# A change to a kernel

A Trainium2 kernel in Tile for eight cores. Each change is traced through the code before it is run; then its result is given, and at the end why.

## The inputs

From the reference program:

~~~python
D_MODEL = 1024
BATCH = 1
SEQ = 2048
DEPTH = 1
N_MIXERS = 4
EPS = 1e-6
CONV_WIDTH = 31
HGRN_EXPAND = 128
HGRN_HEADS = D_MODEL // HGRN_EXPAND
HGRN_CHUNK = 64
POOL_WINDOWS = (2, 4, 8, 16)
POOL_GROUPS = len(POOL_WINDOWS)
POOL_DIM = D_MODEL // POOL_GROUPS
SB_HEADS = 16
SB_HEAD_DIM = D_MODEL // SB_HEADS
SB_BLOCK = 128
MOE_GROUPS = 4
MOE_EXPERTS_PER_GROUP = 8
MOE_EXPERTS = MOE_GROUPS * MOE_EXPERTS_PER_GROUP
MOE_TOP_K = 2
MOE_HIDDEN = D_MODEL // 2
MOE_BLOCK = 128
kernel_name = "hybrid_interleaved_conv_hgrn2_pool_stickbreak_hmoe"
_drawn_inputs = setup_float32
def setup_float32(seed: int = 0) -> dict:
    key = jax.random.key(0)
    ks = iter(jax.random.split(key, 40))
    def nrm(shape, scale):
        return jax.random.normal(next(ks), shape, jnp.float32) * scale
    D = D_MODEL
    NA, NB, NC, ND = (_n_layers_of(m) for m in range(N_MIXERS))
    inv = D ** -0.5
    E, F = MOE_EXPERTS, MOE_HIDDEN
    return {
        "x": nrm((BATCH, SEQ, D), 1.0),
        "c": nrm((BATCH, D), 1.0),
        "ada_w": nrm((DEPTH, D, 6 * D), 0.5 * inv),
        "ada_b": nrm((DEPTH, 6 * D), 0.02),
        "norm_mix_g": 1.0 + nrm((DEPTH, D), 0.05),
        "norm_ffn_g": 1.0 + nrm((DEPTH, D), 0.05),
        "final_g": 1.0 + nrm((D,), 0.05),
        "conv_w_in": nrm((NA, D, 2 * D), inv),
        "conv_b_in": nrm((NA, 2 * D), 0.02),
        "conv_w_dw": nrm((NA, CONV_WIDTH, D), CONV_WIDTH ** -0.5),
        "conv_b_dw": nrm((NA, D), 0.02),
        "conv_ln_g": 1.0 + nrm((NA, D), 0.05),
        "conv_ln_b": nrm((NA, D), 0.02),
        "conv_w_out": nrm((NA, D, D), inv),
        "hgrn_w_in": nrm((NB, D, 4 * D), inv),
        "hgrn_lb_logits": nrm((DEPTH, D), 0.5),
        "hgrn_norm_g": 1.0 + nrm((NB, D), 0.05),
        "hgrn_w_out": nrm((NB, D, D), inv),
        "pool_w": nrm((NC, POOL_GROUPS, POOL_DIM, POOL_DIM), POOL_DIM ** -0.5),
        "pool_b": nrm((NC, D), 0.02),
        "pool_scale": 1.0 + nrm((NC, D), 0.1),
        "sb_w_qkv": nrm((ND, D, 3 * D), inv),
        "sb_w_out": nrm((ND, D, D), inv),
        "moe_w_rg": nrm((DEPTH, D, MOE_GROUPS), inv),
        "moe_b_rg": nrm((DEPTH, MOE_GROUPS), 0.01),
        "moe_w_re": nrm((DEPTH, D, E), inv),
        "moe_b_re": nrm((DEPTH, E), 0.01),
        "moe_w_gate": nrm((DEPTH, E, D, F), inv),
        "moe_w_up": nrm((DEPTH, E, D, F), inv),
        "moe_w_down": nrm((DEPTH, E, F, D), F ** -0.5),
    }
def setup_float32(seed=0):
    import zlib
    import numpy as np
    out = dict(_drawn_inputs(seed))
    spreads = {}
    factors = {'ada_b': 2.886,
     'norm_mix_g': 4.592,
     'norm_ffn_g': 3.051,
     'conv_b_in': 8.0,
     'conv_b_dw': 7.935,
     'conv_ln_g': 4.365,
     'conv_ln_b': 8.0,
     'moe_b_rg': 8.0,
     'moe_b_re': 8.0}
    for name, (base, spread) in spreads.items():
        noise = np.random.default_rng([zlib.crc32(name.encode()), seed]).standard_normal(out[name].shape)
        drawn = base * np.exp(spread * noise) if base else spread * noise
        out[name] = __import__('jax').numpy.asarray(drawn.astype(out[name].dtype))
    for name, factor in factors.items():
        out[name] = (out[name] * factor).astype(out[name].dtype)
    return out
def setup_inputs():
    return {k: jnp.asarray(v).astype(jnp.bfloat16) for k, v in setup_float32(0).items()}
~~~

## The kernel

This version passes the check below. Parts that the changes do not touch are left out, as marked.

~~~python
import numpy as np
from concourse import mybir
import concourse.bass as bass
from concourse.libnrt import PhysicalAddress, get_dma_mask_from_physical, logical_to_physical_core_id
BF = mybir.dt.bfloat16
F32 = mybir.dt.float32
F16 = mybir.dt.float16
I32 = mybir.dt.int32
U32 = mybir.dt.uint32
AX = ("core_a", "core_b", "hbm")
ALU = mybir.AluOpType
AF = mybir.ActivationFunctionType
GROUP = [list(range(8))]
EPS = 1e-6
NEG = -1e30
def input_shard_spec():
    return {"ada_w": (None, None, AX)}
def kernel(tc, ins, outs):
    nc = tc.nc
    out = outs[0]
    V, S, G, T = nc.vector, nc.scalar, nc.gpsimd, nc.tensor
    pid = nc.partition_id()
    tab = np.zeros((8, 128, 2), np.float32)
    for r in range(8):
        tab[r, :, 0] = r
        tab[r, :, 1] = 1.0 if r else 0.0
    tab_d = nc.inline_tensor(tab)
    id_d = nc.inline_tensor(np.eye(128, dtype=np.float32))
    tri_d = nc.inline_tensor(np.triu(np.ones((128, 128), np.float32), 1))
    hbuf = nc.dram_tensor("hbuf", [2048, 1024], BF)
    ybuf = nc.dram_tensor("ybuf", [2048, 1024], BF)
    rbuf = nc.dram_tensor("rbuf", [2048, 1024], BF)
    ubuf = nc.dram_tensor("ubuf", [1024, 292], F16)
    keep = tc.sbuf_pool(name="keep", bufs=1)
    kp = keep.__enter__()
    def kt(shape, dt, name):
        return kp.tile(shape, dt, name=name)
    pidt = kt([128, 2], F32, "pidt")
    id32 = kt([128, 128], F32, "id32")
    id16 = kt([128, 128], F16, "id16")
    idb = kt([128, 128], BF, "idb")
    tri16 = kt([128, 128], F16, "tri16")
    tri32 = kt([128, 128], F32, "tri32")
    ones32 = kt([128, 128], F32, "ones32")
    ones16 = kt([128, 128], F16, "ones16")
    onesb = kt([128, 128], BF, "onesb")
    nc.scalar.dma_start(out=id32[:], in_=id_d[:, :])
    V.tensor_copy(id16[:], id32[:])
    V.tensor_copy(idb[:], id32[:])
    V.memset(ones32[:], 1.0)
    V.memset(ones16[:], 1.0)
    V.memset(onesb[:], 1.0)
    tiny = kt([1, 8], F32, "tiny")
    V.memset(tiny[:], 0.0)
    S.activation(tiny[:], tiny[:], AF.Sigmoid)
    mhalf = kt([128, 4], F32, "mhalf")
    V.memset(mhalf[:], -0.5)
    def rsqrt(ap):
        G.tensor_tensor(ap, ap, mhalf[:, 0:ap.shape[-1]], ALU.pow)
    W = []
    for g in range(4):
        W.append([None, None, None])
    for g in range(2):
        W[g] = [kt([128, 8, 512], BF, f"wg{g}"), kt([128, 8, 512], BF, f"wu{g}"), kt([128, 4, 1024], BF, f"wd{g}")]
    wr = kt([128, 8, 36], BF, "wr")
    br = kt([1, 36], BF, "br")
    xo = kt([128, 2, 1024], BF, "xo")
    A2b = kt([128, 1024], F32, "A2b")
    B2b = kt([128, 1024], F32, "B2b")
    modT = kt([128, 48], F32, "modT")
    VT = kt([128, 128], F32, "VT")
    A2 = kt([128, 8], F32, "A2")
    wr32 = kt([128, 8, 36], F32, "wr32")
    wrA = kt([128, 8, 36], F32, "wrA")
    br32 = kt([1, 36], F32, "br32")
    browb = kt([128, 36], F32, "browb")
    SL = [kt([128, 512], F16, f"sl{i}") for i in range(2)]
    ysb = [kt([128, 1024], BF, f"ysb{i}") for i in range(6)]
    zz = kt([128, 512], BF, "zz")
    bcol = kt([128, 5, 8], F32, "bcol")
    bhi = kt([128, 5, 8], F16, "bhi")
# ... lines 82 to 84 left out
    wob = r1p.tile([128, 8, 1024], BF, name="wob")
    wo = wob[:].bitcast(F16)
    yT = r1p.tile([128, 8, 256], F16, name="yT")
    r2 = tc.sbuf_pool(name="r2", bufs=1, side="right")
    r2p = r2.__enter__()
    win = r2p.tile([128, 8, 2048], BF, name="win")
    hT = r2p.tile([128, 8, 289], F16, name="hT")
    U = r2p.tile([128, 8, 292], F16, name="U")
    U4 = r2p.tile([128, 8, 4, 284], F16, name="U4")
    wdT = r2p.tile([128, 8, 32], BF, name="wdT")
    wS = r2p.tile([128, 4, 8, 8], BF, name="wS")
    i4 = r2p.tile([128, 32], BF, name="i4")
    g1h = r2p.tile([128, 1024], F16, name="g1h")
    D = r2p.tile([128, 8, 4, 8, 32], BF, name="D")
# ... lines 99 to 102 left out
    ada = cp.tile([128, 8, 768], BF, name="ada")
    vrow = cp.tile([128, 128], BF, name="vrow")
    xh = cp.tile([32, 1024], BF, name="xh")
    wdr = cp.tile([31, 1024], BF, name="wdr")
# ... lines 107 to 114 left out
    def load_vec(n, q):
        ap = ins[n]
        src = ap[:] if len(ap.shape) == 1 else ap[0, :]
        cnt = dict(vecs)[n]
        q.dma_start(out=vrow[off[n]:off[n] + cnt, :], in_=src.rearrange("(k p) -> k p", p=128))
    crow = cp.tile([8, 128], BF, name="crow")
    hoff = ((pid + 7) % 8) * 256 + 224
    def load_ada(h):
        nc.sync.dma_start(out=ada[:, 4 * h:4 * h + 4, :],
                          in_=ins["ada_w"][0, 512 * h:512 * h + 512, :].rearrange("(k p) f -> p k f", p=128))
    nc.sync.dma_start(out=crow[:], in_=ins["c"][0, :].rearrange("(k p) -> k p", p=128))
    load_ada(0)
    nc.sync.dma_start(out=xo[:], in_=ins["x"][0, bass.ds(pid * 256, 256), :].rearrange("(i p) f -> p i f", p=128))
    nc.sync.dma_start(out=xh[:], in_=ins["x"][0, bass.ds(hoff, 32), :])
    load_ada(1)
    nc.scalar.dma_start(out=pidt[:], in_=tab_d[bass.ds(pid, 1), :, :].rearrange("a p c -> p (a c)"))
# ... lines 131 to 136 left out
    def load_win(c):
        for half in range(2):
            c0 = half * 1024 + c * 256
            nc.sync.dma_start(out=win[:, :, c0:c0 + 256], in_=w_in[:, c0:c0 + 256].rearrange("(k p) f -> p k f", p=128))
    load_win(0)
    def load_w(g, n):
        src = ins[("moe_w_gate", "moe_w_up", "moe_w_down")[n]]
        nc.sync.dma_start(out=W[g][n][:], in_=src[0, bass.ds(pid + g * 8, 1), :, :].rearrange("a (k p) f -> p (a k) f", p=128))
    def rowcast(halves, items):
        for n, dst in items:
            for h in range(2):
                for kk in range(4):
                    k = 4 * h + kk
                    for x, src in enumerate((bhi, blo)):
                        T.matmul(halves[h][:, kk * 128:(kk + 1) * 128], src[:, n, k:k + 1].to_broadcast([128, 128]), id16[:],
                                 start=(x == 0), stop=(x == 1))
                S.activation(dst[:, h * 512:(h + 1) * 512], halves[h], AF.Copy)
    with tc.psum_pool(name="psA", bufs=1) as pp:
        pm = pp.tile([128, 2, 512], F32, name="pm")
        pcv = pp.tile([128, 256], BF, name="pcv")
        T.transpose(pcv[:, 128:136], crow[:], idb[0:8, 0:8])
        cT = cp.tile([128, 8], F32, name="cT")
        V.tensor_copy(cT[:], pcv[:, 128:136])
        sg = cp.tile([128, 8], F32, name="csg")
        S.activation(sg[:], cT[:], AF.Sigmoid)
        cs = cp.tile([128, 8], F32, name="cs")
        V.tensor_tensor(cs[:], cT[:], sg[:], ALU.mult)
        chl = cp.tile([128, 8, 2], F16, name="chl")
# ... lines 165 to 171 left out
        mymod = cp.tile([128, 6], F32, name="mymod")
        V.tensor_reduce(mymod[:], pm[:, :, 0:12].rearrange("p h (t n) -> p t h n", n=2), mybir.AxisListType.XY, ALU.add)
        amod = cp.tile([128, 8, 6], F32, name="amod")
        V.tensor_copy(win[0:1, 0, 256:262], mymod[0:1, :])
        for c in range(1, 4):
            load_win(c)
        nc.sync.dma_start(out=wob[:], in_=ins["conv_w_out"][0].rearrange("(k p) f -> p k f", p=128))
        nc.sync.dma_start(out=wr[:, :, 0:4], in_=ins["moe_w_rg"][0].rearrange("(k p) f -> p k f", p=128))
        nc.sync.dma_start(out=wr[:, :, 4:36], in_=ins["moe_w_re"][0].rearrange("(k p) f -> p k f", p=128))
        nc.sync.dma_start(out=br[:, 0:4], in_=ins["moe_b_rg"][:, :])
        nc.sync.dma_start(out=br[:, 4:36], in_=ins["moe_b_re"][:, :])
        pw = pp.tile([128, 8, 32], BF, name="pwd")
        for k in range(8):
# ... lines 185 to 187 left out
        ss = cp.tile([128, 3], F32, name="ss")
        V.memset(ss[:], 1.0)
        jk = cp.tile([128, 1024], BF, name="jkp")
# ... lines 191 to 193 left out
        rs = cp.tile([128, 3], F32, name="rs")
        V.tensor_scalar(rs[:], ss[:], 1.0 / 1024, EPS, ALU.mult, ALU.add)
        rsqrt(rs[:])
        xs = cp.tile([128, 3, 1024], F16, name="xs")
        V.tensor_scalar(xs[:, 0, :], xo[:, 0, :], rs[:, 0:1], None, ALU.mult)
        S.activation(xs[:, 1, :], xo[:, 1, :], AF.Copy, scale=rs[:, 1:2])
        V.tensor_scalar(xs[0:32, 2, :], xh[:], rs[0:32, 2:3], None, ALU.mult)
        for t_ in [zz] + SL + ysb:
            tc.keep_in_program_order(V.memset(t_[:], 0.0))
        px = [pp.tile([128, 2, 512], F16, name=f"px{kk}") for kk in range(4)]
# ... lines 204 to 217 left out
        A1 = cp.tile([128, 8], F32, name="A1")
        V.scalar_tensor_tensor(A1[:], sc1, 1.0, VT[:, off["norm_mix_g"]:off["norm_mix_g"] + 8], ALU.add, ALU.mult)
        V.tensor_copy(hT[:, :, 288], sh1)
        for k in range(8):
            if k in (1, 4, 6):
                S.activation(hT[:, k, 0:288], px[k // 2][:, k % 2, 0:288], AF.Copy, scale=A1[:, k:k + 1])
            else:
                V.tensor_scalar(hT[:, k, 0:288], px[k // 2][:, k % 2, 0:288], A1[:, k:k + 1], None, ALU.mult)
        V.scalar_tensor_tensor(A2[:], sc2, 1.0, VT[:, off["norm_ffn_g"]:off["norm_ffn_g"] + 8], ALU.add, ALU.mult)
# ... lines 227 to 239 left out
        for k in range(8):
            (V if k in (0, 1, 3) else G).tensor_tensor(
                D[:, k], i4[:, None, None, :].to_broadcast([128, 4, 8, 32]), wS[:, :, k, :, None].to_broadcast([128, 4, 8, 32]), ALU.mult)
    r3.__exit__(None, None, None)
    r4 = tc.sbuf_pool(name="r4", bufs=1, side="right")
    r4p = r4.__enter__()
    y16 = r4p.tile([128, 8, 256], F16, name="y16")
    ysq = r4p.tile([128, 8, 256], BF, name="ysq")
    rl = r4p.tile([128, 2, 2, 128], F16, name="rl")
    st = r4p.tile([128, 4, 2], F32, name="st")
    z16 = r4p.tile([128, 128], F16, name="z16")
# ... lines 251 to 255 left out
    Y = [ppc.tile([128, 2, 256], F32, name=f"Y{i}") for i in range(4)]
# ... lines 257 to 260 left out
    def conv(u):
        for m_ in range(8):
            for i in range(4):
                T.matmul(units[u][32 * i:32 * i + 32, :], D[:, u, i, m_, :], U4[:, u, i, 4 * m_:4 * m_ + 256],
                         start=(m_ == 0), stop=(m_ == 7), tile_position=(0, 32 * i))
        V.tensor_scalar(y16[:, u, :], units[u], bdw[:, u:u + 1], None, ALU.add)
        S.activation(ysq[:, u, :], units[u], AF.Square, bias=bdw[:, u:u + 1])
    with tc.psum_pool(name="psB", bufs=2) as pp:
        for ct in range(8):
            pa = pp.tile([128, 289], F32, name="pa")
            pg = pp.tile([128, 289], F32, name="pg")
# ... lines 272 to 274 left out
            bb = wk2.tile([128, 2], F32, name="bb")
            V.tensor_tensor(bb[:, 1:2], pg[:, 288:289], bin_[:, 8 + ct:9 + ct], ALU.add)
            sgt = wk2.tile([128, 288], F32, name="sgt")
# ... lines 278 to 280 left out
            V.tensor_scalar(U[:, ct, 0:32], U[:, ct, 0:32], pidt[:, 1:2], None, ALU.mult)
            nc.sync.dma_start(out=ubuf[ct * 128:ct * 128 + 128, :], in_=U[:, ct, :])
            if ct in (1, 3, 5, 6, 7):
                c0 = ct - 1 if ct < 6 else ct
                for s_ in range(4):
                    q = G if ct < 6 else (nc.sync, nc.scalar)[s_ % 2]
                    q.dma_start(out=U4[32 * s_:32 * s_ + 32, c0:ct + 1, :, :].rearrange("c k i x -> c (k i) x"),
                                      in_=ubuf[c0 * 128:ct * 128 + 128, s_ + 2:s_ + 286].rearrange("(k c) x -> c k x", c=32))
# ... lines 289 to 295 left out
    V.tensor_copy(W[0][0][0:1, 0, 0:8], U4[0:1, 7, 0, 0:8])
    tc.keep_in_program_order(V.memset(zz[0:1, 0:8], 0.0))
    for n in range(8):
        nc.sync.dma_start(out=ybuf[256 * n:256 * n + 256, :].rearrange("(p c) (h f) -> p (c h) f", p=128, h=2),
                          in_=zz[:, None, :].to_broadcast([128, 4, 512]))
    for g, n in ((0, 0), (0, 1), (0, 2), (1, 0), (1, 1)):
        load_w(g, n)
    with tc.psum_pool(name="psD", bufs=1) as pp:
        pst = pp.tile([128, 4], F32, name="pst")
        plt = pp.tile([128, 2, 2, 128], F32, name="pln")
        RC = [pp.tile([128, 512], F32, name=f"rc{i}") for i in range(2)]
        T.matmul(pst[:], z16[:], ones16[:, 0:4], start=True, stop=False)
        def stats(u):
            for t in range(2):
                for x, (src, one) in enumerate(((y16, ones16), (ysq, onesb))):
                    T.matmul(pst[:, 2 * x + t:2 * x + t + 1], src[:, u, t * 128:(t + 1) * 128], one[:, 0:1], start=False,
                             stop=(u == 7 and x == 1 and t == 1))
# ... lines 313 to 318 left out
        tc.keep_in_program_order(V.tensor_copy(br32[:], br[:]))
        tc.keep_in_program_order(V.tensor_tensor(wrA[:], wr32[:], A2[:, :, None].to_broadcast([128, 8, 36]), ALU.mult))
        T.matmul(RC[0][:, 0:36], ones32[0:1, :], br32[:], start=True, stop=False)
        for k in range(8):
            T.matmul(RC[0][:, 0:36], bcol[:, 2, k:k + 1].to_broadcast([128, 128]), wr32[:, k, :], start=False, stop=(k == 7))
        tc.keep_in_program_order(V.tensor_copy(browb[:], RC[0][:, 0:36]))
        for u in range(6, 8):
# ... lines 326 to 337 left out
        for t in range(2):
            dl = wk2.tile([128, 2, 128], F32, name="dl")
# ... lines 340 to 345 left out
        for t in range(2):
            c = slice(128 * t, 128 * t + 128)
            zc = wk2.tile([128, 8, 128], F16, name="zc")
            tc.keep_in_program_order(V.tensor_tensor(zc[:], y16[:, :, c], rl[:, t, 0:1, :].to_broadcast([128, 8, 128]), ALU.mult))
            tc.keep_in_program_order(V.tensor_tensor(zc[:], zc[:], rl[:, t, 1:2, :].to_broadcast([128, 8, 128]), ALU.add))
            for u in range(8):
                S.activation(yT[:, u, c], zc[:, u, :], AF.Silu, scale=lng[:, u:u + 1], bias=lnb[:, u:u + 1])
# ... lines 353 to 358 left out
    x2 = lp.tile([128, 2, 1024], F32, name="x2")
    hi = lp.tile([128, 2, 1024], BF, name="hi")
    for g in range(2, 4):
        W[g] = [lp.tile([128, 8, 512], BF, name=f"wg{g}"), lp.tile([128, 8, 512], BF, name=f"wu{g}"), lp.tile([128, 4, 1024], BF, name=f"wd{g}")]
# ... lines 363 to 372 left out
    g2h, fgb = lp.tile([128, 1024], F16, name="g2h"), A2b
    junk2 = wk.tile([128, 1024], BF, name="junk2")
    gp = wk.tile([128, 2, 8], F32, name="gp")
    V.memset(gp[:], NEG)
    V.memset(route[:], 0.0)
    with tc.psum_pool(name="psE", bufs=1) as pp, \
            tc.collective(replica_groups=GROUP, shared_outs=[hbuf[:, :], aroute[:]], sems=2) as cc:
        po = [[pp.tile([128, 512], F32, name=f"po{i}{n}") for n in range(2)] for i in range(2)]
        s2s = [wk.tile([128, 1], F32, name="s2") for _ in range(2)]
        def normed(i):
            h2 = wk.tile([128, 1024], F32, name="h2")
            for n in range(2):
                c = slice(n * 512, (n + 1) * 512)
                tc.keep_in_program_order(V.scalar_tensor_tensor(h2[:, c], po[i][n][:], s2s[i][:], A2b[:, c], ALU.mult, ALU.mult))
                tc.keep_in_program_order(V.tensor_tensor(hi[:, i, c], h2[:, c], B2b[:, c], ALU.add))
        def spread(i, q):
            cc.remote_dma_broadcast_einops(hbuf[:, :].rearrange("(x R p) f -> x p R f", R=8, p=64)[2 * i + q], hi[64 * q:64 * q + 64, i, :],
                                           remote_sem=cc.sems[0], repeat="R p f -> S p R f")
# ... lines 391 to 396 left out
        hlT = [wk.tile([128, 8, 128], F32, name="hlT") for _ in range(2)]
        plx = pp.tile([128, 72], F32, name="pl")
        pl = [plx[:, 36 * i:36 * i + 36] for i in range(2)]
        for i in range(2):
            sq = wk.tile([128, 2], F32, name="sq")
            V.tensor_copy(x2[:, i, 0:512], po[i][0][:])
            S.activation(junk2[:, 0:512], po[i][0][:], AF.Square, accum_out=sq[:, 0:1])
            S.activation(x2[:, i, 512:1024], po[i][1][:], AF.Copy)
            S.activation(junk2[:, 0:512], po[i][1][:], AF.Square, accum_out=sq[:, 1:2])
            s2 = s2s[i]
            V.tensor_tensor(s2[:], sq[:, 0:1], sq[:, 1:2], ALU.add)
            V.tensor_scalar(s2[:], s2[:], 1.0 / 1024, EPS, ALU.mult, ALU.add)
            rsqrt(s2[:])
            for n in range(2):
                pt = pp.tile([128, 4, 128], F32, name=f"pt{(2 * i + n) % 3}")
                for k in range(4):
                    T.transpose(pt[:, k, :], x2[:, i, (4 * n + k) * 128:(4 * n + k + 1) * 128], id32[:])
                if n:
                    V.tensor_copy(hlT[i][:, 4:8], pt[:])
                else:
                    S.activation(hlT[i][:, 0:4], pt[:], AF.Copy)
            if i == 0:
                normed(0)
                spread(0, 0)
            for k in range(8):
                T.matmul(pl[i], hlT[i][:, k, :], wrA[:, k, :], start=(k == 0), stop=(k == 7))
        L = wk.tile([128, 2, 36], F32, name="L")
        for i in range(2):
            V.scalar_tensor_tensor(L[:, i, :], pl[i], s2s[i][:], browb[:], ALU.mult, ALU.add)
        V.tensor_copy(gp[:, :, 0:4], L[:, :, 0:4])
        gm = wk.tile([128, 2, 8], F32, name="gm")
        gi = wk.tile([128, 2, 8], U32, name="gi")
        for i in range(2):
            V.max(gm[:, i, :], gp[:, i, :])
        for i in range(2):
            V.max_index(gi[:, i, :], gm[:, i, :], gp[:, i, :])
        V.tensor_copy(route[:, :, 0], gi[:, :, 0])
        oh = wk.tile([128, 2, 4], F32, name="oh")
        V.tensor_tensor(oh[:], iota4[:, None, 0:4].to_broadcast([128, 2, 4]), route[:, :, 0:1].to_broadcast([128, 2, 4]), ALU.is_equal)
        ing4 = wk.tile([128, 2, 4, 8], F32, name="ing4")
        V.tensor_tensor(ing4[:], L[:, :, 4:36].rearrange("p i (g e) -> p i g e", g=4), oh[:, :, :, None].to_broadcast([128, 2, 4, 8]), ALU.mult)
        ing = wk.tile([128, 2, 8], F32, name="ing")
        V.tensor_reduce(ing[:], ing4[:].rearrange("p i g e -> p i e g"), mybir.AxisListType.X, ALU.add)
        v8 = wk.tile([128, 2, 8], F32, name="v8")
        i8 = wk.tile([128, 2, 8], U32, name="i8")
        for i in range(2):
            V.max(v8[:, i, :], ing[:, i, :])
        for i in range(2):
            V.max_index(i8[:, i, :], v8[:, i, :], ing[:, i, :])
        V.tensor_copy(route[:, :, 1:3], i8[:, :, 0:2])
        cc.remote_dma_broadcast_einops(aroute[:].rearrange("p r i f -> p r (i f)"), route[:].rearrange("p i f -> p (i f)"),
                                       remote_sem=cc.sems[1], repeat="R p f -> S p R f")
        tc.keep_in_program_order(V.tensor_copy(hi[64:128, 0, 0:2], hi[64:128, 0, 0:2]))
        spread(0, 1)
        normed(1)
        for q in range(2):
            spread(1, q)
        for n, dst in ((3, g2h), (4, fgb)):
            for h in range(2):
                pt = pp.tile([128, 4, 128], F32, name=f"pt{(2 * n + h) % 3}")
                for kk in range(4):
                    for x, src in enumerate((bhi, blo)):
                        tc.keep_in_program_order(T.matmul(
                            pt[:, kk, :], src[:, n, 4 * h + kk:4 * h + kk + 1].to_broadcast([128, 128]), id16[:],
                            start=(x == 0), stop=(x == 1)))
                tc.keep_in_program_order(S.activation(dst[:, h * 512:(h + 1) * 512], pt[:].rearrange("p a b -> p (a b)"), AF.Copy))
        tc.keep_in_program_order(V.tensor_tensor(dd[:, :, 0:4], gp[:, :, 0:4], gm[:, :, 0:1].to_broadcast([128, 2, 4]), ALU.subtract))
        V.tensor_tensor(dd[:, :, 4], v8[:, :, 0], v8[:, :, 1], ALU.subtract)
        V.tensor_tensor(dd[:, :, 5], v8[:, :, 1], v8[:, :, 0], ALU.subtract)
        S.activation(sp[:], dd[:], AF.Tanh, scale=0.5)
        cc.wait_inc(cc.sems[1], 16, acquire=[aroute[:]])
        cc.wait_inc(cc.sems[0], 64, acquire=[hbuf[:, :]])
    wpool.__exit__(None, None, None)
    r1.__exit__(None, None, None)
    mpool = tc.sbuf_pool(name="moe", bufs=1)
    mp = mpool.__enter__()
    xg = mp.tile([128, 12, 1024], BF, name="xg")
    xsT = [mp.tile([128, 8, 512], BF, name=f"xsT{i}") for i in range(2)]
    hid = [mp.tile([128, 4, 512], BF, name=f"hid{i}") for i in range(2)]
    psG = tc.psum_pool(name="psG", bufs=1)
    psg = psG.__enter__()
    PG = [psg.tile([128, 512], F32, name=f"pgt{i}") for i in range(2)]
    PU = [psg.tile([128, 512], F32, name=f"put{i}") for i in range(2)]
    PD = [psg.tile([128, 512], F32, name=f"pdt{i}") for i in range(2)]
    S.activation(hid[0][0:1, 0, 0:8], zz[0:1, 0:8], AF.Silu)
    io128 = kt([128, 128], F32, "io128")
    G.iota(io128[:], [[1, 128]], base=0, channel_multiplier=0, allow_small_or_imprecise_dtypes=True)
    io16 = kt([128, 128], F16, "io16")
    V.tensor_copy(io16[:], io128[:])
    tok1 = kt([128, 16], F32, "tok1")
    G.iota(tok1[:], [[64, 8], [1024, 2]], base=1, channel_multiplier=1, allow_small_or_imprecise_dtypes=True)
    G.tensor_scalar(tok1[64:128, :], tok1[64:128, :], 448.0, None, ALU.add)
    gofs = kt([128, 16, 4], F32, "gofs")
    G.iota(gofs[:], [[0, 16], [512, 4]], base=1, channel_multiplier=0, allow_small_or_imprecise_dtypes=True)
    cofs = kt([1, 4, 4], F32, "cofs")
    G.iota(cofs[:], [[0, 4], [128, 4]], base=0, channel_multiplier=0, allow_small_or_imprecise_dtypes=True)
    rt = aroute[:].rearrange("p r i f -> p (r i) f")
    m = kt([128, 17, 4], F16, "m")
    V.memset(m[:], 0.0)
    pos = kt([128, 16, 4], F32, "pos")
    tot = kt([1, 4], F32, "tot")
    cnt = kt([1, 4, 4], I32, "cnt")
    flag = kt([1, 2], I32, "flag")
    qofs = kt([128, 16], F32, "qofs")
    G.iota(qofs[:], [[128, 8], [0, 2]], base=1, channel_multiplier=0, allow_small_or_imprecise_dtypes=True)
    q1 = kt([128, 16], F32, "q1")
    mf = kt([128, 16, 4], F16, "mf")
    gidx = kt([128, 16], I32, "gidx")
    sidx = kt([128, 16], I32, "sidx")
    ipool = tc.sbuf_pool(name="idx", bufs=1)
    ip = ipool.__enter__()
    it = {}
    def itile(shape, dt, name):
        if name not in it:
            it[name] = ip.tile(shape, dt, name=name)
        return it[name]
    def positions(ps):
        mine = itile([128, 16], F16, "mine")
        m2 = itile([128, 16], F16, "m2")
        V.tensor_scalar(mine[:], rt[:, :, 1], pidt[:, 0:1], None, ALU.is_equal)
        V.tensor_scalar(m2[:], rt[:, :, 2], pidt[:, 0:1], None, ALU.is_equal)
        V.tensor_tensor(mine[:], mine[:], m2[:], ALU.add)
        V.tensor_tensor(mf[:], iota4[:, None, 0:4].to_broadcast([128, 16, 4]), rt[:, :, 0:1].to_broadcast([128, 16, 4]), ALU.is_equal)
        V.tensor_tensor(m[:, 0:16, :], mf[:], mine[:, :, None].to_broadcast([128, 16, 4]), ALU.mult)
        pc = ps[:, 0:68].rearrange("p (j g) -> p j g", g=4)
        T.matmul(pc, tri16[:], m[:], start=True, stop=False)
        for j in range(16):
            T.matmul(pc[:, j + 1:17, :], ones16[:], m[:, j:j + 1, :].to_broadcast([128, 16 - j, 4]), start=False, stop=(j == 15))
        V.tensor_copy(pos[:], pc[:, 0:16, :])
        S.activation(tot[:], pc[0:1, 16, :], AF.Copy)
        pq = ps[:, 68:84]
        T.matmul(pq, tri16[:], mine[:], start=True, stop=False)
        T.matmul(pq[:, 1:16:2], ones16[:], mine[:, 0:16:2], start=False, stop=True)
    def sendrows(ps):
        pq = ps[:, 68:84]
        qs = itile([128, 16], F32, "qs")
        V.tensor_tensor(q1[:], pq, qofs[:], ALU.add)
        V.tensor_scalar(qs[:], pq, 128.0, 896.0, ALU.is_ge, ALU.mult)
        V.tensor_tensor(q1[:], q1[:], qs[:], ALU.add)
    def counts():
        eq = itile([128, 2, 2, 8], F32, "eq")
        tc.keep_in_program_order(V.tensor_tensor(eq[:], iota4[:, None, None, :].to_broadcast([128, 2, 2, 8]), route[:, :, 1:3, None].to_broadcast([128, 2, 2, 8]),
                        ALU.is_equal))
        ind = itile([128, 2, 8], F16, "ind")
        V.tensor_tensor(ind[:], eq[:, :, 0, :], eq[:, :, 1, :], ALU.add)
        i8 = itile([128, 16, 8], F16, "i8")
        i9 = itile([128, 16, 8], F16, "i9")
        for t_, f in ((i8, 1), (i9, 2)):
            tc.keep_in_program_order(V.tensor_tensor(
                t_[:], iota4[:, None, :].to_broadcast([128, 16, 8]), rt[:, :, f:f + 1].to_broadcast([128, 16, 8]), ALU.is_equal))
        V.tensor_tensor(i8[:], i8[:], i9[:], ALU.add)
        pe = itile([128, 16, 4, 8], F16, "pe")
        V.tensor_tensor(pe[:], mf[:, :, :, None].to_broadcast([128, 16, 4, 8]), i8[:, :, None, :].to_broadcast([128, 16, 4, 8]), ALU.mult)
        sn = itile([128, 2, 4], F32, "sn")
        tc.keep_in_program_order(V.tensor_scalar(sn[:], sp[:, :, 0:4], -1.0, 1.0, ALU.mult, ALU.add))
        V.tensor_scalar(sp[:], sp[:], 1.0, None, ALU.add)
# ... lines 553 to 560 left out
    def flags(pe, eq, ind):
        pr = PD[0][:, 0:16].rearrange("p (i c) -> p i c", i=2)
        T.matmul(pr, tri16[:], ind[:], start=True, stop=False)
        T.matmul(pr[:, 1, :], ones16[:], ind[:, 0, :], start=False, stop=True)
        V.tensor_tensor(eq[:], eq[:], pr[:, :, None, :].to_broadcast([128, 2, 2, 8]), ALU.mult)
        rp = itile([128, 2, 2], F32, "rp")
        V.tensor_reduce(rp[:], eq[:], mybir.AxisListType.X, ALU.add)
        rq = itile([128, 2, 2], F32, "rq")
        V.tensor_scalar(rq[:], rp[:], 128.0, 896.0, ALU.is_ge, ALU.mult)
        V.scalar_tensor_tensor(rp[:], route[:, :, 1:3], 128.0, rp[:], ALU.mult, ALU.add)
        V.tensor_tensor(rq[:], rq[:], rp[:], ALU.add)
        V.tensor_copy(ri[:], rq[:])
        pn = PD[1][0:1, 0:256]
        for i in range(2):
            T.matmul(pn.rearrange("p (d x) -> p d x", d=8), ones16[:, 0:1],
                     pe[:].rearrange("p (d i) g c -> p d i (g c)", i=2)[:, :, i, :], start=(i == 0), stop=(i == 1))
        ce = itile([1, 32], F32, "ce")
        cp = itile([1, 64], F32, "cp")
        V.tensor_reduce(ce[:], pn.rearrange("p (d x) -> p x d", d=8), mybir.AxisListType.X, ALU.add)
        V.tensor_reduce(cp[:].rearrange("p (d c) -> p d c", d=8), pn.rearrange("p (d g c) -> p d c g", d=8, g=4), mybir.AxisListType.X, ALU.add)
        fl = itile([1, 2], F32, "fl")
        V.tensor_reduce(fl[:, 0:1], ce[:], mybir.AxisListType.X, ALU.max)
        V.tensor_reduce(fl[:, 1:2], cp[:], mybir.AxisListType.X, ALU.max)
        V.tensor_scalar(fl[:, 0:1], fl[:, 0:1], 512.0, None, ALU.is_gt)
        V.tensor_scalar(fl[:, 1:2], fl[:, 1:2], 128.0, None, ALU.is_gt)
        V.tensor_copy(flag[:], fl[:])
    def build(r, pp):
        mm = itile([128, 16, 4], F32, "mm")
        V.scalar_tensor_tensor(mm[:], pos[:], 512.0 * (r + 1), m[:, 0:16, :], ALU.is_lt, ALU.mult)
        if r:
            V.scalar_tensor_tensor(mm[:], pos[:], 512.0 * r, mm[:], ALU.is_ge, ALU.mult)
        tt = itile([128, 16, 4], F32, "tt")
        V.scalar_tensor_tensor(tt[:], pos[:], -512.0 * r, gofs[:], ALU.add, ALU.add)
        V.tensor_tensor(tt[:], tt[:], mm[:], ALU.mult)
        slot = itile([128, 16], F32, "slot")
        V.tensor_reduce(slot[:], tt[:], mybir.AxisListType.X, ALU.add)
        sloti = itile([128, 16], I32, "sloti")
        V.tensor_scalar(sloti[:], slot[:], -1.0, None, ALU.add)
        hi7 = itile([128, 16], I32, "hi7")
        V.tensor_scalar(hi7[:], sloti[:], 7, None, ALU.logical_shift_right)
        lo7 = itile([128, 16], I32, "lo7")
        V.tensor_scalar(lo7[:], sloti[:], 127, None, ALU.bitwise_and)
        lo7f = itile([128, 16], F32, "lo7f")
        V.tensor_copy(lo7f[:], lo7[:])
        lo7h = itile([128, 16], F16, "lo7h")
        V.tensor_copy(lo7h[:], lo7[:])
        oB = itile([128, 16, 16], F16, "oB")
        V.tensor_tensor(oB[:], io128[:, None, 0:16].to_broadcast([128, 16, 16]), hi7[:, :, None].to_broadcast([128, 16, 16]), ALU.is_equal)
        oBt = itile([128, 16, 2, 16], F16, "oBt")
        oA = itile([128, 16, 128], F16, "oA")
        for j in range(13, 16):
            G.tensor_scalar(oA[:, j, :], io16[:], lo7f[:, j:j + 1], None, ALU.is_equal)
        for x, (v_, eng) in enumerate(((tok1, V), (q1, G))):
            eng.tensor_tensor(oBt[:, :, x, :], oB[:], v_[:, :, None].to_broadcast([128, 16, 16]), ALU.mult)
        for j in (slice(0, 7), slice(7, 13)):
            w = j.stop - j.start
            V.tensor_tensor(oA[:, j, :], io16[:, None, :].to_broadcast([128, w, 128]), lo7h[:, j, None].to_broadcast([128, w, 128]), ALU.is_equal)
        cf = itile([1, 4, 4], F32, "cf")
        tr_ = itile([1, 4], F32, "totr")
        tc.keep_in_program_order(V.tensor_scalar(tr_[:], tot[:], -512.0 * r, None, ALU.add))
        V.tensor_tensor(cf[:], tr_[:, :, None].to_broadcast([1, 4, 4]), cofs[:], ALU.is_gt)
        V.tensor_scalar(cf[:], cf[:], 127.0, 1.0, ALU.mult, ALU.add)
        V.tensor_scalar(cf[:, :, 0], tr_[:], 1.0, 512.0, ALU.max, ALU.min)
        V.tensor_copy(cnt[:], cf[:])
        pi = pp.tile([128, 2, 16], F32, name="pi")
        for j in range(16):
            T.matmul(pi[:], oA[:, j, :], oBt[:, j], start=(j == 0), stop=(j == 15))
        V.tensor_scalar(gidx[:], pi[:, 0, :], -1.0, 0.0, ALU.add, ALU.max)
        V.tensor_scalar(sidx[:], pi[:, 1, :], -1.0, None, ALU.add)
    ENG = ((T, mybir.EngineType.PE), (S, mybir.EngineType.Activation), (V, mybir.EngineType.DVE))
    def chunk(c):
        G.indirect_dma_start(xg[:, c % 12, :], None, hbuf[:, :], bass.IndirectOffsetOnAxis(ap=gidx[:, c:c + 1], axis=0))
    def widths(engs, gs=range(4)):
        for eng, et in engs:
            for g in gs:
                _, ns = nc.values_load_multi_w_load_instructions(cnt[0:1, g, :], engines=(et,), min_val=1, max_val=512,
                                                                  skip_runtime_bounds_check_because="clamped to 1..512 where computed")
                reg = eng.shape_register
                eng.move_shape([reg(4 * g + c) for c in range(4)], [[(1, ns[0])]] + [[(1, n), (128, 4)] for n in ns[1:]])
                if eng is T:
                    eng.move_shape([reg(16 + 3 * g + c) for c in range(3)], [[(1, n)] for n in ns[1:]])
                elif eng is V:
                    eng.move_shape([reg(16 + 2 * g + x) for x in range(2)], [[(1, ns[2]), (w, 8)] for w in (128, 512)])
                else:
                    eng.move_shape([reg(16 + 4 * g + x) for x in range(4)],
                                   [[(1, n), (w, 8)] for n in (ns[1], ns[3]) for w in (128, 512)])
    def fold(g, eng, ks):
        for k in ks:
            tc.keep_in_program_order(eng.tensor_tensor(W[g][2][:, k, 512:1024], W[g][2][:, k, 512:1024], g2h[:, 512:1024], ALU.mult))
    def experts(pt, key, first=False):
        sh = lambda ap, eng, i: ap.shape_from_register(eng.shape_register(i))
        ycount = [0]
        pts = [pt_[:] for pt_ in pt] + [pd[:].bitcast(BF).rearrange("p (k m) -> p k m", k=8) for pd in PD]
        def trans(g, c):
            p_ = pts[c % (2 if g else 4)]
            f = (lambda ap: sh(ap, T, 15 + 3 * g + c)) if c else (lambda ap: ap)
            for k in range(8):
                T.matmul(f(p_[:, k, :]), xg[:, (4 * g + c) % 12, k * 128:(k + 1) * 128], f(idb[:]), start=True, stop=True, is_transpose=True)
            dst = xsT[g % 2][:, :, c * 128:(c + 1) * 128]
            if c % 2:
                S.activation(sh(dst, S, 17 + 4 * g + c - 1), sh(p_, S, 16 + 4 * g + c - 1), AF.Copy)
            elif c:
                V.tensor_copy(sh(dst, V, 17 + 2 * g), sh(p_, V, 16 + 2 * g))
            else:
                V.tensor_copy(dst, p_)
        def gate_up(g, hook=None):
            for mt in range(4):
                pg, pu, sl = PG[mt % 2], PU[mt % 2], SL[mt % 2]
                for ps, w in ((pg, W[g][0]), (pu, W[g][1])):
                    for k in range(8):
                        T.matmul(sh(ps[:], T, 4 * g), w[:, k, mt * 128:(mt + 1) * 128], sh(xsT[g % 2][:, k, :], T, 4 * g),
                                 start=(k == 0), stop=(k == 7))
                S.activation(sh(sl[:], S, 4 * g), sh(pg[:], S, 4 * g), AF.Silu)
                V.tensor_tensor(hid[g % 2][:, mt, :], pu[:], sl[:], ALU.mult)
                if hook and mt == 1:
                    hook()
        def down(g, c):
            f = (lambda ap, eng: sh(ap, eng, 4 * g + c)) if c else (lambda ap, eng: ap)
            y = ysb[ycount[0] % 6]
            pd = (PD, (PG[0], PU[0]))[c % 2]
            ycount[0] += 1
            for h in range(2):
                for mt in range(4):
                    T.matmul(f(pd[h][:], T), hid[g % 2][:, mt, c * 128:(c + 1) * 128], f(W[g][2][:, mt, h * 512:(h + 1) * 512], T),
                             start=(mt == 0), stop=(mt == 3))
                if h:
                    S.activation(f(y[:, 512:1024], S), f(pd[h][:], S), AF.Copy)
                else:
                    V.tensor_tensor(y[:, 0:512], pd[h][:], g2h[:, 0:512], ALU.mult)
            sc = G.indirect_dma_start(ybuf[:, :], bass.IndirectOffsetOnAxis(ap=sidx[:, 4 * g + c:4 * g + c + 1], axis=0), y[:], None,
                                      bounds_check=2047, oob_is_err=False)
            tc.declare_no_dep(sc.ins, group=key, reason="distinct rows")
            tc.add_to_no_dep_group(key, sc.ins)
        for c in range(4):
            trans(0, c)
        for c in range(12, 16):
            chunk(c)
        if first:
            fold(1, G, range(4))
            cs = counts()
        gate_up(0, (lambda: flags(*cs)) if first else None)
        for g in range(4):
            for todo in ((trans, 0), (trans, 1), (down, 3), (down, 2), (trans, 2), (down, 1), (trans, 3), (down, 0)):
                if todo[0] is down:
                    down(g, todo[1])
                elif g < 3:
                    trans(g + 1, todo[1])
            if first and not g:
                tc.keep_in_program_order(G.tensor_copy(W[3][0][0:1, 0, 0:8], zz[0:1, 0:8]))
                for n in range(3):
                    load_w(3, n)
            if first and g < 2:
                fold(g + 2, G, range(4))
            if g < 3:
                gate_up(g + 1)
    with tc.psum_pool(name="psF", bufs=1) as pp:
        ps = pp.tile([128, 512], F32, name="ps")
        positions(ps)
        sendrows(ps)
        build(0, pp)
        for c in range(12):
            chunk(c)
        for g, n in ((1, 2), (2, 0)):
            G.tensor_copy(W[g][n][0:1, 0, 0:8], xg[0:1, 11, 0:8])
        for g, n in ((1, 2), (2, 0), (2, 1), (2, 2)):
            load_w(g, n)
        fold(0, V, range(4))
        widths(ENG[1:])
        for g in range(4):
            widths(ENG[:1], (g,))
            for t_ in ((PG + PU)[2 * (g % 2):2 * (g % 2) + 2], (PD[g % 2],))[0] + ([PD[g]] if g < 2 else []):
                tc.keep_in_program_order(T.matmul(t_[:], zz[:, 0:128], zz[:], start=True, stop=True))
    with tc.psum_pool(name="psH", bufs=1) as pp:
        experts([pp.tile([128, 8, 128], BF, name=f"ptx{i}") for i in range(2)], "sc0", True)
    over = nc.values_load(flag[0:1, 0:1], min_val=0, max_val=1)
    with tc.If(over > 0):
        for r in range(1, 4):
            with tc.psum_pool(name=f"psF{r}", bufs=1) as pp:
                build(r, pp)
                for c in range(12):
                    chunk(c)
                widths(ENG)
            with tc.psum_pool(name=f"psH{r}", bufs=1) as pp:
                experts([pp.tile([128, 8, 128], BF, name=f"ptx{r}{i}") for i in range(2)], f"sc{r}")
    ipool.__exit__(None, None, None)
    psG.__exit__(None, None, None)
    mpool.__exit__(None, None, None)
    with tc.sbuf_pool(name="fin", bufs=1, side="right") as fp, tc.psum_pool(name="psZ", bufs=1) as pp:
        dw = fp.tile([128, 2, 2, 128], F16, name="dw")
        for i in range(2):
            for n in range(2):
                V.tensor_scalar(dw[:, i, n, :], id16[:], wgt[:, i, n:n + 1], None, ALU.mult)
        orecv = fp.tile([128, 8, 2, 1024], BF, name="orecv")
        yy = [[fp.tile([128, 1024], BF, name=f"y{i}{n}") for n in range(2)] for i in range(2)]
        oo = [fp.tile([128, 1024], BF, name=f"oo{i}") for i in range(2)]
        with tc.collective(replica_groups=GROUP, shared_outs=[rbuf[:, :], orecv[:]], sems=6) as cc:
            def back(h):
                r_ = slice(1024 * h, 1024 * h + 1024)
                cc.remote_dma_broadcast_einops(rbuf[r_, :].rearrange("(R t) f -> R t f", R=8), ybuf[r_, :], remote_sem=cc.sems[h],
                                               rearrange="R (S t) f -> S R t f")
            back(0)
            more = nc.values_load(flag[0:1, 1:2], min_val=0, max_val=1)
            with tc.If(more > 0):
# ... lines 764 to 769 left out
            P = tc.keep_in_program_order
            P(cc.rebase())
            for i in range(2):
                acc = fp.tile([128, 1024], F32, name=f"acc{i}")
                accf = acc
                jk = fp.tile([128, 1024], BF, name="jk")
                s3 = fp.tile([128, 3], F32, name=f"s3{i}")
                hs = [slice(0, 512), slice(512, 1024)]
                for h, c in enumerate(hs):
                    pf = pp.tile([128, 512], F32, name=f"pf{i}{h}")
# ... lines 780 to 791 left out
                for arm in tc.SwitchCoreId([mybir.EngineType.Pool, mybir.EngineType.SP], n=128):
# ... lines 793 to 797 left out
                    for h, c in enumerate(hs):
# ... lines 799 to 801 left out
                        if rank:
                            cc.remote_dma(orecv[:, rank, i, c], oo[i][:, c], remote_sem=sem, pid=pas[0].pnc,
                                          routing_id=pas[0].rid, dma_engine_mask=masks[rank])
                        else:
                            if not h:
                                if i:
                                    G.tensor_scalar(oo[i][:, hs[1]], accf[:, hs[1]], s3[:, 2:3], None, ALU.mult)
                                nc.sync.dma_start(out=dst[:, 0, :], in_=oo[i][:])
                            cc.wait_inc(sem, sum(bin(k).count("1") for k in masks[1:]), acquire=[orecv[:, :, i, c]])
                            nc.sync.dma_start(out=dst[:, 1:8, c], in_=orecv[:, 1:8, i, c])
    late.__exit__(None, None, None)
    keep.__exit__(None, None, None)
~~~

## The check

Each version is built for the chip and then run in the instruction-level simulator with its race detector on. The run must end, and the outputs must be finite and agree with the reference within bounds. A version can fail by a data race, a semaphore race, a deadlock, NaN or inf, wrong values, a read of memory that it has not written, or a refusal by the build. The simulator fills memory that was never written with NaN and refuses most reads of bytes that still belong to an earlier tile. Tile gives a tile its slot at its first write; tiles of one tag take their slots in the order in which the code first writes them, while other ready work may be reordered; a deadlock over slots is found when the kernel is built.

## Change 1, to the kernel above

~~~diff
--- before.py
+++ after.py
@@ -1,5 +1,6 @@
 import numpy as np
 from concourse import mybir
+from concourse.dve_ops import TENSOR_MUL_SAT
 import concourse.bass as bass
 from concourse.libnrt import PhysicalAddress, get_dma_mask_from_physical, logical_to_physical_core_id
 BF = mybir.dt.bfloat16
@@ -650,6 +651,7 @@
     def experts(pt, key, first=False):
         sh = lambda ap, eng, i: ap.shape_from_register(eng.shape_register(i))
         ycount = [0]
+        mul = lambda out, a, b: V.custom_op(TENSOR_MUL_SAT, out=out, in0=a, in1=b, s0=3.4e38, s1=-3.4e38)
         pts = [pt_[:] for pt_ in pt] + [pd[:].bitcast(BF).rearrange("p (k m) -> p k m", k=8) for pd in PD]
         def trans(g, c):
             p_ = pts[c % (2 if g else 4)]
@@ -671,7 +673,7 @@
                         T.matmul(sh(ps[:], T, 4 * g), w[:, k, mt * 128:(mt + 1) * 128], sh(xsT[g % 2][:, k, :], T, 4 * g),
                                  start=(k == 0), stop=(k == 7))
                 S.activation(sh(sl[:], S, 4 * g), sh(pg[:], S, 4 * g), AF.Silu)
-                V.tensor_tensor(hid[g % 2][:, mt, :], pu[:], sl[:], ALU.mult)
+                mul(sh(hid[g % 2][:, mt, :], V, 4 * g), sh(pu[:], V, 4 * g), sh(sl[:], V, 4 * g))
                 if hook and mt == 1:
                     hook()
         def down(g, c):
@@ -686,7 +688,7 @@
                 if h:
                     S.activation(f(y[:, 512:1024], S), f(pd[h][:], S), AF.Copy)
                 else:
-                    V.tensor_tensor(y[:, 0:512], pd[h][:], g2h[:, 0:512], ALU.mult)
+                    mul(f(y[:, 0:512], V), f(pd[h][:], V), f(g2h[:, 0:512], V))
             sc = G.indirect_dma_start(ybuf[:, :], bass.IndirectOffsetOnAxis(ap=sidx[:, 4 * g + c:4 * g + c + 1], axis=0), y[:], None,
                                       bounds_check=2047, oob_is_err=False)
             tc.declare_no_dep(sc.ins, group=key, reason="distinct rows")
~~~

### Trace

1. Hunks in order.
 - Import: adds the name `TENSOR_MUL_SAT`.
 - `experts`: adds the helper `mul`, a VectorE custom op with two tensor inputs and immediates ±3.4e38.
 - `gate_up`: the product of `pu` (PU banks, F32 PSUM) and `sl` (F16 SBUF) into `hid[g % 2][:, mt, :]` (BF, SBUF) now takes its extent from V's shape register `4 * g` instead of a fixed 512.
 - `down`: the product of `pd[0]` and `g2h` into `y[:, 0:512]` takes V's register `4 * g + c` for c of 1 to 3, and stays full for c = 0.
 - No pool, tag, semaphore or tile is added.

2. Are the V registers set? `widths(ENG[1:])` runs for S and V before `experts`, and again in each overflow round. For each g it executes `eng.move_shape([reg(4 * g + c) for c in range(4)], [[(1, ns[0])]] + [[(1, n), (128, 4)] for n in ns[1:]])`. V's later call uses registers 16 + 2g and 17 + 2g, which start at 16, so registers 0 to 15 survive. Both extents are defined.

3. Are the operands legal? In `gate_up`, one input is PSUM and one is SBUF, with output in SBUF, so the rule of at most one PSUM tensor input from the Trainium skill (PSUM) holds. In `down` the inputs are PSUM `pd[0]` and SBUF `g2h`, again one each. All start at partition 0, so the quadrant condition cannot arise. Whether the custom op takes a register shape is not something the Trainium skill says; the verdict does not rest on it.

4. What values do the registers hold? `build` writes `V.tensor_scalar(cf[:, :, 0], tr_[:], 1.0, 512.0, ALU.max, ALU.min)`, so ns[0] is the exact token count of expert g, clamped to 1..512. The other entries are `127 * flag + 1`, so 1 or 128. With 2048 tokens and two of 32 experts each, the mean count is 128. Take tot = 150 as an example: ns = [150, 128, 1, 1].

5. `down`, first multiply: does a shortened `y` write leave unwritten bytes for the scatter? With n = 1 the op writes columns 0, 128, 256 and 384. The scatter reads all of `y[:]`. The prologue has `for t_ in [zz] + SL + ysb:` with a memset to 0.0, so every `ysb` byte has a writer. With n = 128 the shape covers all 512 columns. This place closes on that memset.

6. `gate_up`, g = 0, mt = 0, tot = 150. T fills PG[0] and PU[0] columns 0 to 149, S writes SL[0] columns 0 to 149. The old V instruction multiplied all 512 columns: the tail of `pu` had been written by the priming `T.matmul(t_[:], zz[:, 0:128], zz[:], start=True, stop=True)`, and the tail of `sl` by the memset. It therefore gave every column of `hid[0][:, 0, :]` a value. The new instruction writes columns 0 to 149 only. Trips mt = 1, 2 and 3 do the same to their planes.

7. Who else writes `hid`? The printed lines show `S.activation(hid[0][0:1, 0, 0:8], zz[0:1, 0:8], AF.Silu)`, eight elements on one partition. `hid` is not in the memset list and is allocated in pool `moe`, opened after `wpool` and `r1` are closed. So `hid[0][:, mt, 150:512]` has no writer.

8. Who reads those columns? After `gate_up(0)` the order for g = 0 puts `down(0, 3)` first. Its matmul takes `hid[g % 2][:, mt, c * 128:(c + 1) * 128]` as stationary operand, with no `f` around it: columns 384 to 511, all 128 of them, on all partitions. Register shapes narrow only the output and the moving weight, to 4 columns. So the first call reads 128 unwritten columns. `down(0, 2)` reads 256 to 383, and `down(0, 1)` reads 128 to 255, of which 22 are written.

9. Could the count hide it? Only tot ≥ 512 fills columns 384 to 511, four times the mean, and it would have to hold for both first users of the buffers, g = 0 and g = 1, on every core. Later g = 2 and 3 reuse what g = 0 and 1 left, but come after the bad read.

10. Would unused rows make it harmless? Bad stationary columns give bad output rows for empty slots, and `sidx` there is -1, which `bounds_check=2047, oob_is_err=False` is meant to drop. That protects `ybuf` values, but the matmul has already read the bytes, and the check fails on the read itself.

11. Forecast: the deciding fault is certain on every schedule, since it is a missing writer and not an ordering: `down(0, 3)` loads `hid[0]` columns that nothing in tile `hid0` wrote, either NaN fill or bytes of an earlier tile. NaN on the way is the second reading of the same event. The expected failure is a read of unwritten memory.

Verdict before the run: it reads memory that it has not written, or goes out of bounds (chance of passing: 6 in 100).

### Result

The version read memory that it had not written, or went out of bounds.

~~~text
concourse.bass_interp.WorkerFailure: Worker process crashed during simulation: 1 (exit code 1), 2 (exit code 1), 4 (exit code 1), 5 (exit code 1), 6 (exit code 1), 7 (exit code 1), 8 (exit code 1)
Worker 1 raised RuntimeError: Attempt to read data for sbuf tensor hid0_1346 (id: 136) accessed memory that's potentially conflicting with
- ysq_413 (line 248, id: 75)
(The other workers' errors are in this exception's `raised`, and on stderr.)
~~~

## Trying a fix

Steps 6 to 8 found this: the message's `hid0_1346` is `hid[0]`, its columns past the count unwritten and still belonging to `ysq_413`. A repair must give both `hid` tiles a full first write; a zero fill at allocation does so and keeps every narrowed multiply.

~~~diff
--- before.py
+++ after.py
@@ -475,4 +475,6 @@
     xsT = [mp.tile([128, 8, 512], BF, name=f"xsT{i}") for i in range(2)]
     hid = [mp.tile([128, 4, 512], BF, name=f"hid{i}") for i in range(2)]
+    for t_ in hid:
+        V.memset(t_[:], 0.0)
     psG = tc.psum_pool(name="psG", bufs=1)
     psg = psG.__enter__()
~~~

Every column that `down` loads from `hid[0]` or `hid[1]` is then zero, a current product or a finite older one, and the rows of empty slots are dropped at the scatter. `y` keeps its own zero fill. No space is added, and the tiles' earlier owners precede the fill in program order. What remains is a second fault behind the first, most likely in how the custom op handles register shapes or its values. Chance of passing: 85 in 100.

The patched version stopped with an error in the simulator.

~~~text
concourse.bass_interp.WorkerFailure: Worker process crashed during simulation: 1 (exit code 1), 2 (exit code 1), 3 (exit code 1), 4 (exit code 1), 5 (exit code 1), 6 (exit code 1), 7 (exit code 1), 8 (exit code 1)
Worker 1 raised AssertionError: TENSOR_MUL_SAT: shape register 3 has more than the 1 free dims of its stream
(The other workers' errors are in this exception's `raised`, and on stderr.)
~~~

### A second try, on top of the first

The run shows the first fault gone: no conflict on `hid0` remains, and one that it hid now shows. `TENSOR_MUL_SAT` refuses shape register 3 because its stream has 1 free dimension. Register 3 is `4 * g + c` for g = 0, c = 3, used first by `down(0, 3)`. `widths` gives registers with c above 0 the two pairs `[(1, n), (128, 4)]`, while `y[:, 0:512]`, `pd[h][:]` and `g2h[:, 0:512]` each have one free dimension. The new multiply in `down` set it off, for c of 1 to 3 in every g. `gate_up` uses register `4 * g`, a single pair, and fits. A repair must give this call an extent of one dimension; the fixed 512 does, leaving the registers and the narrowed `gate_up` as they are.

~~~diff
--- before.py
+++ after.py
@@ -691,5 +691,5 @@
                     S.activation(f(y[:, 512:1024], S), f(pd[h][:], S), AF.Copy)
                 else:
-                    mul(f(y[:, 0:512], V), f(pd[h][:], V), f(g2h[:, 0:512], V))
+                    mul(y[:, 0:512], pd[h][:], g2h[:, 0:512])
             sc = G.indirect_dma_start(ybuf[:, :], bass.IndirectOffsetOnAxis(ap=sidx[:, 4 * g + c:4 * g + c + 1], axis=0), y[:], None,
                                       bounds_check=2047, oob_is_err=False)
~~~

No two-pair register now reaches the custom op, and c = 0 already used this plain form. For c of 1 to 3 the op again reads all 512 columns of `pd[0]`, as the passing kernel did, over banks that the priming matmuls filled; rows of empty slots are dropped at the scatter. The main risk is the custom op meeting another limit or odd stale values, which the full-width reads make slightly likelier. Chance of passing: 88 in 100.

The patched version passed the check.

The pass confirms both parts together: the zero fill of `hid` and the plain multiply in `down`; no run tested the second without the first, and the patched version was not run on a chip. Both faults are cured. Given up is the shortened multiply in `down` for c of 1 to 3; the one in `gate_up` stays. V's registers `4 * g + 1` to `4 * g + 3` are still set in `widths`, but no printed line now uses them.

## Why change 1 failed

A write shaped by a register covers only the register's extent, while a stationary operand that carries no shape is read whole. Before the change, the full-width multiply over primed `PU` banks and zeroed `SL` tiles wrote all 512 columns of each `hid` plane. That the reader in the first message is `down(0, 3)` is likely, from code order.

The second rule comes from the second run's message: this custom op takes a shape register with no more free dimensions than its stream has. A two-pair register on a flat 512-column operand breaks it. The plain `V.tensor_tensor` in `down` used no shape register.

On a chip the stale columns of the first fault produce output rows only for empty slots, whose `sidx` of -1 `bounds_check=2047, oob_is_err=False` is meant to drop. No run here tested whether silicon drops -1, so harm there is unclear.

The trace in hindsight. Steps 6 to 8 decided the first fault. The result settles step 11's two readings: the refusal named bytes of an earlier tile, not NaN.

Step 5 is false where it says "With n = 1 the op writes columns 0, 128, 256 and 384" and "This place closes on that memset". The memset does give `y` its writer, but the op never writes those columns: the second run shows it refusing the two-pair register on the flat operand. That fault was hidden behind the first.

Step 3 left open whether the custom op takes a register shape, and the first verdict did not need it. The tries answer it: the two-pair form in `down` is refused on these flat operands, and the patched version runs the op in `gate_up` with a one-pair register.

To carry over. When a write is narrowed to a runtime count, check every reader that still takes the full extent, and who else writes the remaining bytes of that tile before its first read. When the narrowing comes with a new op, check also which shapes that op takes. `TENSOR_MUL_SAT` takes no register with more free dimensions than its stream, while the passing kernel's `S.activation` in `down` takes the two-pair registers on flat operands.
